# A change to a kernel

A Trainium2 kernel in Tile for eight cores. Each change is traced through the code before it is run; then its result is given, and at the end why.

## The inputs

From the reference program:

~~~python
D_MODEL = 2048
BATCH = 1
SEQ = 256
DEPTH = 1
HEAD_DIM = 128
LRU_BLOCKS = 6
LRU_BD = 128
LRU_W = LRU_BLOCKS * LRU_BD
LRU_C = 8.0
CONV_W = 4
SWA_HEADS = 6
SWA_W = SWA_HEADS * HEAD_DIM
DILATED_PATTERNS = ((128, 1), (512, 4), (2048, 16))
SB_HEADS = 4
SB_W = SB_HEADS * HEAD_DIM
MIX_W = LRU_W + SWA_W + SB_W
IN_W = 2 * LRU_W + 3 * SWA_W + 3 * SB_W
Q_BLOCK = 128
REL_BUCKETS = 32
REL_MAX_DIST = 2048
PEER_HEADS = 8
PEER_NKEYS = 128
PEER_EXPERTS = PEER_NKEYS * PEER_NKEYS
PEER_DQ = 256
PEER_TOPK = 16
TOK_BLOCK = 128
NEG_INF = -1e30
EPS = 1e-6
kernel_name = "hybrid_lru_dilated_stickbreak_peer_block"
_drawn_inputs = setup_float32
def setup_float32(seed: int = 0) -> dict:
    key = jax.random.key(0)
    ks = jax.random.split(key, 24)
    D = D_MODEL
    f32 = jnp.float32
    def nrm(k, shape, s):
        return jax.random.normal(k, shape, f32) * s
    u = jax.random.uniform(ks[13], (DEPTH, LRU_W), f32, minval=0.9, maxval=0.999)
    sig = u ** (1.0 / LRU_C)
    lam = jnp.log(sig) - jnp.log1p(-sig)
    return {
        "x": nrm(ks[0], (BATCH, SEQ, D), 1.0),
        "c": nrm(ks[1], (BATCH, D), 1.0),
        "w_mod": nrm(ks[2], (DEPTH, D, 6 * D), 0.5 * D ** -0.5),
        "b_mod": nrm(ks[3], (DEPTH, 6 * D), 0.02),
        "norm_mix": 1.0 + nrm(ks[4], (DEPTH, D), 0.02),
        "norm_ffn": 1.0 + nrm(ks[5], (DEPTH, D), 0.02),
        "w_in": nrm(ks[6], (DEPTH, D, IN_W), D ** -0.5),
        "conv_w": nrm(ks[7], (DEPTH, CONV_W, LRU_W), CONV_W ** -0.5),
        "conv_b": nrm(ks[8], (DEPTH, LRU_W), 0.02),
        "lru_w_rec": nrm(ks[9], (DEPTH, LRU_BLOCKS, LRU_BD, LRU_BD), LRU_BD ** -0.5),
        "lru_b_rec": nrm(ks[10], (DEPTH, LRU_W), 0.02),
        "lru_w_in": nrm(ks[11], (DEPTH, LRU_BLOCKS, LRU_BD, LRU_BD), LRU_BD ** -0.5),
        "lru_b_in": nrm(ks[12], (DEPTH, LRU_W), 0.02),
        "lru_lambda": lam,
        "rel_bias": nrm(ks[14], (REL_BUCKETS, SWA_HEADS), 0.1),
        "gnorm_lru": 1.0 + nrm(ks[15], (DEPTH, LRU_W), 0.02),
        "gnorm_swa": 1.0 + nrm(ks[16], (DEPTH, SWA_W), 0.02),
        "gnorm_sb": 1.0 + nrm(ks[17], (DEPTH, SB_W), 0.02),
        "w_out": nrm(ks[18], (DEPTH, MIX_W, D), MIX_W ** -0.5),
        "peer_wq": nrm(ks[19], (DEPTH, D, PEER_HEADS * PEER_DQ), D ** -0.5),
        "peer_subkeys": nrm(ks[20], (DEPTH, PEER_HEADS, 2, PEER_NKEYS, PEER_DQ // 2), (PEER_DQ // 2) ** -0.5),
        "peer_u": nrm(ks[21], (DEPTH, PEER_EXPERTS, D), D ** -0.5),
        "peer_v": nrm(ks[22], (DEPTH, PEER_EXPERTS, D), 1.0),
        "final_norm": 1.0 + nrm(ks[23], (D,), 0.02),
    }
def setup_float32(seed=0):
    import zlib
    import numpy as np
    out = dict(_drawn_inputs(seed))
    spreads = {}
    factors = {'norm_mix': 3.73,
     'conv_b': 2.819,
     'lru_b_rec': 31.574,
     'lru_b_in': 24.613,
     'rel_bias': 3.337,
     'gnorm_lru': 96.27,
     'gnorm_swa': 99.625,
     'gnorm_sb': 124.255,
     'final_norm': 23.201,
     'norm_ffn': 18.718}
    for name, (base, spread) in spreads.items():
        noise = np.random.default_rng([zlib.crc32(name.encode()), seed]).standard_normal(out[name].shape)
        drawn = base * np.exp(spread * noise) if base else spread * noise
        out[name] = jnp.asarray(drawn.astype(out[name].dtype))
    for name, factor in factors.items():
        out[name] = (out[name] * factor).astype(out[name].dtype)
    return out
def setup_inputs():
    return {k: jnp.asarray(v).astype(jnp.bfloat16) for k, v in setup_float32(0).items()}
~~~

## The kernel

This version passes the check below. Parts that the changes do not touch are left out, as marked.

~~~python
import numpy as np
import concourse.bass as bass
from concourse import mybir
from concourse.kernels.custom_comms.mesh import (
    tile_mesh_allgather_device,
    tile_mesh_alltoall_device,
    tile_mesh_reducescatter_device,
)
AF = mybir.ActivationFunctionType
ALU = mybir.AluOpType
BF = mybir.dt.bfloat16
F32 = mybir.dt.float32
U32 = mybir.dt.uint32
AX = mybir.AxisListType.X
GROUPS = [list(range(8))]
EPS = 1e-6
SCALE = 128.0 ** -0.5
def input_shard_spec():
    ax = ("core_a", "core_b", "hbm")
    return {
        "w_out": (None, None, ax),
        "peer_wq": (None, None, ax),
        "peer_subkeys": (None, ax, None, None, None),
        "peer_u": (None, ax, None),
        "peer_v": (None, ax, None),
# ... lines 26 to 32 left out
    mult = (d <= 128).astype(int) + ((d % 4 == 0) & (d <= 512)) + ((d % 16 == 0) & (d <= 2048))
# ... lines 34 to 38 left out
def kernel(tc, ins, outs):
    nc = tc.nc
    V, S, P, T = nc.vector, nc.scalar, nc.gpsimd, nc.tensor
    pid = nc.partition_id()
    isB = pid >= 6
    n6 = nc.s_assert_within(pid - isB * 2, 0, 5)
    p2 = nc.s_assert_within((pid - 6) * isB, 0, 1)
# ... lines 46 to 50 left out
    c_iota = nc.inline_tensor(np.tile(np.arange(128, dtype=np.float32), (128, 1)), name="c_iota")
    c_onehot = nc.inline_tensor(onehot_np, name="c_onehot")
    c_maskrow = nc.inline_tensor(maskrow_np, name="c_maskrow")
    c_sbmask = nc.inline_tensor(sbmask_np, name="c_sbmask")
    from contextlib import ExitStack
    es = ExitStack()
    with es:
        cst = es.enter_context(tc.sbuf_pool(name="cst", bufs=1))
        ps = es.enter_context(tc.psum_pool(name="ps", bufs=1))
        dr = es.enter_context(tc.tile_pool(name="dr", bufs=1, space=bass.MemoryType.DRAM))
        def bank(name="mm", bufs=6):
            return ps.tile([128, 512], F32, name="mm", tag="mm", bufs=bufs)
        def tbank():
            return ps.tile([128, 1024], BF, name="tp", tag="tp", bufs=2)
        ident = cst.tile([128, 128], F32, name="ident")
        identb = cst.tile([128, 128], BF, name="identb")
        iota = cst.tile([128, 128], F32, name="iota")
        iotab = cst.tile([128, 128], BF, name="iotab")
        ones = cst.tile([128, 128], F32, name="ones")
        onesb = cst.tile([128, 1], BF, name="onesb")
        mhalf = cst.tile([128, 8], F32, name="mhalf")
        zeros = cst.tile([128, 256], F32, name="zeros")
        par0 = cst.tile([32, 128], BF, name="par0")
        par = cst.tile([32, 128], BF, name="par")
        pv = cst.tile([128, 64], F32, name="pv")
        V.memset(par[:], 0.0)
        V.memset(ones[:], 1.0)
# ... lines 78 to 89 stand in the diff
            return ap.rearrange("(r p) -> r p", p=128)
        D = nc.sync.dma_start
# ... lines 92 to 104 stand in the diff
        G_(out=par[27:29, :], in_=ins["gnorm_sb"][0, bass.ds(p2 * 256, 256)].rearrange("(r p) -> r p", p=128))
        G_(out=par[12:14, :], in_=ins["norm_ffn"][0, bass.ds(pid * 256, 256)].rearrange("(r p) -> r p", p=128))
# ... lines 107 to 129 stand in the diff
                    d.ins, flight[-depth].ins.name,
                    mybir.DependencyInfo(mybir.DependencyClass.Sync, mybir.DependencyReason.DATA),
                    reason="pace",
                )
            flight.append(d)
            return d
# ... lines 136 to 150 stand in the diff
                bulk(wzs[i][:, kk:kk + 4, :, :], win[:, kk:kk + 4, bass.ds(offB[i], 256)].rearrange("p k (a c) -> p k a c", a=2),
                     cond=isB, cond_hint=False)
# ... lines 153 to 176 stand in the diff
        cth = cst.tile([128, 16], F32, name="cth")
        cs2 = cst.tile([128, 16, 2], BF, name="cs2")
        S.activation(cth[:], col(0, 16), AF.Tanh, scale=0.5)
        V.scalar_tensor_tensor(csf[:], cth[:], 1.0, col(0, 16), ALU.add, ALU.mult)
        V.tensor_scalar(csf[:], csf[:], 0.5, None, ALU.mult)
        V.tensor_copy(cs2[:, :, 0], csf[:])
        V.tensor_tensor(cs2[:, :, 1], csf[:], cs2[:, :, 0], ALU.subtract)
        def mod_piece(w, ns, base, dst):
            mp = bank()
            for s in range(ns):
                for j in range(2):
                    o = (s * 2 + j) * 2
                    for k in range(16):
                        T.matmul(mp[:, o:o + 2], w[s][:, k, j * 128:(j + 1) * 128], cs2[:, k, :],
                                 start=(k == 0), stop=(k == 15))
            t = cst.tile([128, ns * 2], F32, name=f"modt{base}")
# ... lines 193 to 206 stand in the diff
            V.tensor_scalar(t[:], ss, 1.0 / nd, EPS, ALU.mult, ALU.add)
# ... lines 208 to 217 stand in the diff
        for tb in range(2):
# ... lines 219 to 225 stand in the diff
                k = k2 * 2 + kk
                for tb in range(2):
                    o = b[:, kk * 256 + tb * 128:kk * 256 + (tb + 1) * 128]
                    T.matmul(o, xt[:, tb, k * 128:(k + 1) * 128], dg[:, tb, 0, :], start=True, stop=False)
# ... lines 230 to 236 stand in the diff
            hf = early.tile([128, 256], F32, name="hf", tag="hf", bufs=4)
            S.activation(hf[:], xnTs[k // 8][:, k % 8, :], AF.Identity, scale=Af[:, k:k + 1], bias=Bf[:, k:k + 1])
# ... lines 239 to 268 stand in the diff
        V.tensor_scalar(sp[:, 2:3], sp[:, 0:1], 4.0, None, ALU.mult)
# ... lines 270 to 276 stand in the diff
            tpb = tbank()
            for s2 in range(blocks):
                T.transpose(tpb[:, s2 * 128:(s2 + 1) * 128], prob[:, s2 * 128:(s2 + 1) * 128], identb[:])
            pT = early.tile([128, 256], BF, name="pT", tag="pT", bufs=3)
            V.tensor_copy(pT[:, 0:blocks * 128], tpb[:, 0:blocks * 128])
            for s2 in range(blocks):
                T.matmul(dst_ps, vN[:, vsel, s2, :], pT[:, s2 * 128:(s2 + 1) * 128],
                         start=(s2 == 0), stop=(s2 == blocks - 1))
# ... lines 285 to 305 stand in the diff
            xcb = early.tile([128, 256], BF, name="xcb")
            V.tensor_copy(xcb[:], xc)
# ... lines 308 to 313 stand in the diff
            S.activation(a_, thr, AF.Exp, scale=sp[:, 1:2], bias=sp[:, 1:2])
            V.scalar_tensor_tensor(gx, thi, 1.0, xc, ALU.add, ALU.mult)
# ... lines 316 to 336 stand in the diff
                V.reduce_max(st[:, 0:1], L[:, 0:n], AX)
                V.tensor_scalar(st[:, 1:2], st[:, 0:1], -1.0, None, ALU.mult)
                S.activation(L[:, 0:n], L[:, 0:n], AF.Exp, bias=st[:, 1:2], accum_out=st[:, 2:3])
                V.reciprocal(st[:, 3:4], st[:, 2:3])
                Pn = early.tile([128, 256], BF, name=f"Pn{tb}")
                V.tensor_scalar(Pn[:, 0:n], L[:, 0:n], st[:, 3:4], None, ALU.mult)
                pv_mm(Pn, 0, ybp[:, tb * 128:(tb + 1) * 128], tb + 1)
            S.activation(ysq[:, 2:4, :].rearrange("p a b -> p (a b)"), ybp[:, 0:256], AF.Square)
            V.tensor_scalar(yab[:, 1, :], ybp[:, 0:256], col(53), None, ALU.mult)
        with role.Else():
            zq, zk, zv = bank(), bank(), bank()
            for i in range(2):
                zT(wt(i), zq[:, i * 256:(i + 1) * 256])
            for i in range(2):
# ... lines 351 to 357 stand in the diff
            S.copy(vN[:].rearrange("p a b c -> p (a b c)"), zv[:])
            for i in range(2):
                ycp = bank()
                for tb in range(2):
                    n = (tb + 1) * 128
                    lc = bank()
                    T.matmul(lc[:, 0:n], qc[:, i * 256 + tb * 128:i * 256 + (tb + 1) * 128], kc[:, i * 256:i * 256 + n], start=True, stop=True)
                    om, cp = fA[2 * (2 * i + tb)], fA[2 * (2 * i + tb) + 1]
                    S.activation(om[:, 0:n], lc[:, 0:n], AF.Tanh, scale=0.5 * SCALE)
                    V.tensor_scalar(om[:, 0:n], om[:, 0:n], -0.5, 0.5, ALU.mult, ALU.add)
                    V.tensor_tensor(om[:, 0:n], om[:, 0:n], sbm[:, tb, 0:n], ALU.max)
                    V.memset(cp[:, n:n + 1], 1.0)
                    V.tensor_tensor_scan(cp[:, 0:n][:, ::-1], om[:, 0:n][:, ::-1], zeros[:, 0:n], 1.0, ALU.mult, ALU.add)
                    Ab = early.tile([128, 256], BF, name="Ab", tag="Ab", bufs=2)
                    V.tensor_tensor(Ab[:, 0:n], cp[:, 1:n + 1], cp[:, 0:n], ALU.subtract)
                    pv_mm(Ab, i, ycp[:, tb * 128:(tb + 1) * 128], tb + 1)
                S.activation(ysq[:, 2 * i:2 * i + 2, :].rearrange("p a b -> p (a b)"), ycp[:, 0:256], AF.Square)
                V.tensor_scalar(yab[:, i, :], ycp[:, 0:256], col(59 + i), None, ALU.mult)
# ... lines 376 to 390 stand in the diff
            b = bank()
            for j in range(2):
                d = cst.tile([128, 128], F32, name="dgt", tag="dgt", bufs=2)
                V.tensor_scalar(d[:], ident[:], c2[:, j:j + 1], None, ALU.mult)
                T.matmul(b[:, j * 128:(j + 1) * 128], ones[:], d[:], start=True, stop=True)
            r = cst.tile([128, 256], F32, name=name)
            S.copy(r[:], b[:, 0:256])
            return r
        g1b = row_bcast(mine2[:, 0:2], "g1b")
# ... lines 400 to 408 stand in the diff
            V.reduce_sum(gs[:, 1, tb:tb + 1], yssall[:, 0:6, 2 + tb], AX)
            V.reduce_sum(gs[:, 2, tb:tb + 1], yssall[:, 6:8, :].rearrange("p r (a t) -> p t r a", t=2)[:, tb], mybir.AxisListType.XY)
        V.tensor_scalar(gs[:, 2, :], gs[:, 2, :], 768.0 / 512.0, None, ALU.mult)
        gr = rstd_of(gs[:].rearrange("p a b -> p (a b)"), 6, 768, "gr")
        x1 = cst.tile([128, 2, 256], F32, name="x1")
        x1s = cst.tile([128, 2], F32, name="x1s")
        ob_c = bank()
        for tb in range(2):
            ob = bank()
            for r in range(6):
                T.matmul(ob[:, 0:256], yaball[:, r, 0, tb * 128:(tb + 1) * 128], wo[:, r, :], start=(r == 0), stop=(r == 5))
            for r in range(6):
                T.matmul(ob[:, 256:512], yaball[:, r, 1, tb * 128:(tb + 1) * 128], wo[:, 6 + r, :], start=(r == 0), stop=(r == 5))
            for h in range(4):
                T.matmul(ob_c[:, tb * 256:(tb + 1) * 256], yaball[:, 6 + h // 2, h % 2, tb * 128:(tb + 1) * 128], wo[:, 12 + h, :], start=(h == 0), stop=(h == 3))
            mx = late0.tile([128, 256], F32, name="mx", tag="mx", bufs=2)
            V.tensor_scalar(mx[:], ob[:, 0:256], gr[:, tb:tb + 1], None, ALU.mult)
            V.scalar_tensor_tensor(mx[:], ob[:, 256:512], gr[:, 2 + tb:3 + tb], mx[:], ALU.mult, ALU.add)
            V.scalar_tensor_tensor(mx[:], ob_c[:, tb * 256:(tb + 1) * 256], gr[:, 4 + tb:5 + tb], mx[:], ALU.mult, ALU.add)
            V.tensor_tensor(mx[:], mx[:], g1b[:], ALU.mult)
            V.tensor_tensor(x1[:, tb, :], mx[:], xs[:, tb, :], ALU.add)
            S.activation(mx[:], x1[:, tb, :], AF.Square, accum_out=x1s[:, tb:tb + 1])
        x1sall = cst.tile([128, 8, 2], F32, name="x1sall")
        tile_mesh_allgather_device(tc, x1sall[:], x1s[:], "R p f -> S p R f", replica_groups=GROUPS)
        x1t = cst.tile([128, 2], F32, name="x1t")
        V.reduce_sum(x1t[:], x1sall[:].rearrange("p r f -> p f r"), AX)
        x1r = rstd_of(x1t[:], 2, 2048, "x1r")
        h2 = late0.tile([128, 2, 256], BF, name="h2")
        h2T = late0.tile([128, 2, 256], BF, name="h2T")
        for tb in range(2):
# ... lines 439 to 481 stand in the diff
                act_ps[0] = bank()
            ap_ = act_ps[0]
            for k in range(16):
                T.matmul(ap_[:, (e % 2) * 256:(e % 2 + 1) * 256], uTs[e // 2][:, e % 2, k, :], h2k[:, k, :], start=(k == 0), stop=(k == 15))
            if e % 2:
                S.activation(actg[:, e - 1:e + 1, :].rearrange("p a b -> p (a b)"), ap_[:], AF.Gelu_apprx_tanh)
        rt = es.enter_context(tc.sbuf_pool(name="rt", bufs=1))
        skT = rt.tile([128, 2, 128], F32, name="skT")
        tps = tbank()
        for cc in range(2):
            T.transpose(tps[:, cc * 128:(cc + 1) * 128], sk[:, cc, :], identb[:])
        V.tensor_copy(skT[:].rearrange("p a b -> p (a b)"), tps[:, 0:256])
        qp = bank()
        for cc in range(2):
            for k in range(16):
                T.matmul(qp[:, cc * 256:(cc + 1) * 256], wq[:, k, cc * 128:(cc + 1) * 128], h2k[:, k, :], start=(k == 0), stop=(k == 15))
        qT = rt.tile([128, 2, 256], F32, name="qT")
        V.tensor_copy(qT[:].rearrange("p a b -> p (a b)"), qp[:])
        scp = bank()
        for tb in range(2):
            for cc in range(2):
                i = tb * 2 + cc
# ... lines 504 to 513 stand in the diff
        for i in range(4):
            s2 = rt.tile([128, 128], F32, name="s2", tag="s2", bufs=2)
            V.max(v16[:, i, 0:8], sc[:, i, :])
            V.match_replace(s2[:], v16[:, i, 0:8], sc[:, i, :], -1e30)
# ... lines 518 to 521 left out
        cand = rt.tile([128, 2, 256], F32, name="cand")
        best = rt.tile([128, 2, 16], F32, name="best")
        pos = rt.tile([128, 2, 16], U32, name="pos")
        for tb in range(2):
            V.tensor_tensor(cand[:, tb, :].rearrange("p (a b) -> p a b", b=16),
                            v16[:, 2 * tb, :].unsqueeze(2).to_broadcast([128, 16, 16]),
                            v16[:, 2 * tb + 1, :].unsqueeze(1).to_broadcast([128, 16, 16]), ALU.add)
            c2 = rt.tile([128, 256], F32, name="c2", tag="c2", bufs=2)
# ... lines 530 to 534 left out
        ab = rt.tile([128, 2, 2, 16], U32, name="ab")
        abf = rt.tile([128, 2, 2, 16], F32, name="abf")
# ... lines 537 to 539 left out
        nb = rt.tile([128, 2, 2], F32, name="nb")
        lst = rt.tile([128, 3, 2, 16], BF, name="lst")
        ge = rt.tile([128, 2, 16], F32, name="ge")
        V.tensor_scalar(nb[:, 0, :], best[:, :, 0], -1.0, None, ALU.mult)
        for tb in range(2):
            S.activation(ge[:, tb, :], best[:, tb, :], AF.Exp, bias=nb[:, 0, tb:tb + 1], accum_out=nb[:, 1, tb:tb + 1])
        rz = rt.tile([128, 2], F32, name="rz")
        V.reciprocal(rz[:], nb[:, 1, :])
        for tb in range(2):
            V.tensor_scalar(lst[:, 2, tb, :], ge[:, tb, :], rz[:, tb:tb + 1], None, ALU.mult)
        for cc in range(2):
            for tb in range(2):
                ohg = rt.tile([128, 16, 16], F32, name="ohg", tag="ohg", bufs=2)
                V.tensor_tensor(ohg[:], abf[:, cc, tb, :].unsqueeze(2).to_broadcast([128, 16, 16]),
                                iota[:, 0:16].unsqueeze(1).to_broadcast([128, 16, 16]), ALU.is_equal)
                V.tensor_tensor(ohg[:], ohg[:], i16f[:, 2 * tb + cc, :].unsqueeze(1).to_broadcast([128, 16, 16]), ALU.mult)
                with nc.allow_low_precision("indices below 128 are exact"):
                    V.reduce_sum(lst[:, cc, tb, :], ohg[:], AX)
        lp = tbank()
# ... lines 559 to 574 stand in the diff
                oh2 = rt.tile([128, 4, 128], BF, name="oh2", tag="oh2", bufs=3)
                gh1 = rt.tile([128, 4, 128], BF, name="gh1", tag="gh1", bufs=3)
            V.tensor_scalar(oh2[:, t % 4, :], iotab[:], lrf[:, 1, t:t + 1], None, ALU.is_equal)
            V.tensor_scalar(gh1[:, t % 4, :], iotab[:], lrf[:, 0, t:t + 1], lrf[:, 2, t:t + 1], ALU.is_equal, ALU.mult)
            T.matmul(gb[:, (t % 4) * 128:(t % 4 + 1) * 128], oh2[:, t % 4, :], gh1[:, t % 4, :], start=True, stop=True)
            if t % 4 == 3:
# ... lines 581 to 629 stand in the diff
~~~

## The check

Each version is built for the chip and then run in the instruction-level simulator with its race detector on. The run must end, and the outputs must be finite and agree with the reference within bounds. A version can fail by a data race, a semaphore race, a deadlock, NaN or inf, wrong values, a read of memory that it has not written, or a refusal by the build. The simulator fills memory that was never written with NaN and refuses most reads of bytes that still belong to an earlier tile. Tile gives a tile its slot at its first write; tiles of one tag take their slots in the order in which the code first writes them, while other ready work may be reordered; a deadlock over slots is found when the kernel is built.

## Change 1, to the kernel above

~~~diff
--- before.py
+++ after.py
@@ -78,12 +78,12 @@
         V.memset(onesb[:], 1.0)
         V.memset(mhalf[:], -0.5)
         V.memset(zeros[:], 0.0)
-        l8p = es.enter_context(tc.sbuf_pool(name="l8p", bufs=5))
-        b8p = es.enter_context(tc.sbuf_pool(name="b8p", bufs=8))
-        def L8(shape, dt=BF):
-            return l8p.tile(shape, dt, name="l8", tag="l8")
-        def B8(shape, dt=BF, tag="b8", bufs=8):
-            return b8p.tile(shape, dt, name=tag, tag=tag, bufs=bufs)
+        l8p = es.enter_context(tc.sbuf_pool(name="l8p", bufs=1))
+        b8p = es.enter_context(tc.sbuf_pool(name="b8p", bufs=1))
+        def SL(slot, shape, dt=BF):
+            return b8p.tile(shape, dt, name=f"s{slot}", tag=f"s{slot}", bufs=1)
+        def LL(slot, shape, dt=BF):
+            return l8p.tile(shape, dt, name=f"l{slot}", tag=f"l{slot}", bufs=1)
         early_cm = tc.sbuf_pool(name="early", bufs=1)
         early = early_cm.__enter__()
         def rows(ap, n):
@@ -92,13 +92,23 @@
         D(out=par0[0:16, :], in_=rows(ins["c"][0], 16))
         D(out=par0[16:32, :], in_=rows(ins["norm_mix"][0], 16))
         D(out=ident[:], in_=c_ident[:, :])
-        xt = L8([128, 2, 2048])
+        xt = LL(0, [128, 2, 2048])
         wmod = ins["w_mod"][0].rearrange("(k p) (s c) -> p k s c", p=128, s=6)
         bmod = ins["b_mod"][0].rearrange("(s c) -> s c", s=6)
         G_ = P.dma_start
-        G_(out=par[0:12, :], in_=bmod[:, bass.ds(pid * 256, 256)].rearrange("s (r p) -> s r p", p=128))
         wrec = cst.tile([128, 128], BF, name="wrec")
         wgin = cst.tile([128, 128], BF, name="wgin")
+        sbm = early.tile([128, 2, 256], F32, name="sbm")
+        relb = cst.tile([32, 1], BF, name="relb")
+        ohb = early.tile([32, 512], BF, name="ohb")
+        mrow = early.tile([1, 512], F32, name="mrow")
+        flip = cst.tile([128, 128], F32, name="flip")
+        sk = cst.tile([128, 2, 128], BF, name="sk")
+        xs = cst.tile([128, 2, 256], BF, name="xs")
+        G_(out=ohb[:], in_=c_onehot[:, :])
+        G_(out=mrow[:], in_=c_maskrow[:, :])
+        G_(out=relb[:], in_=ins["rel_bias"][:, bass.ds(n6, 1)])
+        G_(out=par[0:12, :], in_=bmod[:, bass.ds(pid * 256, 256)].rearrange("s (r p) -> s r p", p=128))
         for i, nm in enumerate(("conv_b", "lru_b_rec", "lru_b_in", "lru_lambda", "gnorm_lru", "gnorm_swa")):
             G_(out=par[16 + i:17 + i, :], in_=ins[nm][0:1, bass.ds(n6 * 128, 128)])
         G_(out=par[23:27, :], in_=ins["conv_w"][0, :, bass.ds(n6 * 128, 128)])
@@ -107,23 +117,9 @@
         G_(out=par[14:16, :], in_=ins["final_norm"][bass.ds(pid * 256, 256)].rearrange("(r p) -> r p", p=128))
         G_(out=wrec[:], in_=ins["lru_w_rec"][0, bass.ds(n6, 1), :, :].rearrange("o j k -> (o j) k"))
         G_(out=wgin[:], in_=ins["lru_w_in"][0, bass.ds(n6, 1), :, :].rearrange("o j k -> (o j) k"))
-        sbm = early.tile([128, 2, 256], F32, name="sbm")
-        relb = cst.tile([32, 1], BF, name="relb")
-        ohb = early.tile([32, 512], BF, name="ohb")
-        mrow = early.tile([1, 512], F32, name="mrow")
-        flip = cst.tile([128, 128], F32, name="flip")
-        sk = cst.tile([128, 2, 128], BF, name="sk")
-        xs = cst.tile([128, 2, 256], BF, name="xs")
-        G_(out=relb[:], in_=ins["rel_bias"][:, bass.ds(n6, 1)])
-        G_(out=ohb[:], in_=c_onehot[:, :])
-        G_(out=mrow[:], in_=c_maskrow[:, :])
         G_(out=flip[:], in_=c_flip[:, :])
-        G_(out=sbm[:], in_=c_sbmask[:, :, :].rearrange("t p s -> p t s"))
-        G_(out=iota[:], in_=c_iota[:, :])
-        G_(out=sk[:], in_=ins["peer_subkeys"][0, 0].rearrange("c k d -> k c d"))
-        G_(out=xs[:], in_=ins["x"][0].rearrange("(t p) d -> p t d", p=128)[:, :, bass.ds(pid * 256, 256)])
         flight = []
-        def bulk(out, in_, depth=3, **kw):
+        def bulk(out, in_, depth=4, **kw):
             d = nc.sync.dma_start(out=out, in_=in_, **kw)
             if len(flight) >= depth:
                 tc.add_manual_dep(
@@ -136,15 +132,15 @@
         for tb in range(2):
             for q in range(2):
                 bulk(xt[:, tb, q * 1024:(q + 1) * 1024], ins["x"][0, tb * 128:(tb + 1) * 128, q * 1024:(q + 1) * 1024])
-        def load_mod(s, **kw):
-            w = B8([128, 16, 256], **kw)
+        def load_mod(s, tl):
+            w = tl([128, 16, 256])
             for kk in range(0, 16, 4):
                 bulk(w[:, kk:kk + 4, :], wmod[:, kk:kk + 4, s, bass.ds(pid * 256, 256)])
             return w
-        wm1 = [load_mod(s, tag="u8", bufs=2) for s in range(2)]
+        wm1 = [load_mod(s, lambda sh, s=s: SL(s, sh)) for s in range(2)]
         win = ins["w_in"][0].rearrange("(k p) c -> p k c", p=128)
-        wzs = [B8([128, 16, 2, 128], tag="n8", bufs=3) for _ in range(3)]
-        offA = [n6 * 128 + 768, n6 * 128, n6 * 128 + 1536, n6 * 128 + 2304, n6 * 128 + 3072]
+        wzs = [SL(6 + i, [128, 16, 2, 128]) for i in range(3)]
+        offA = [n6 * 128, n6 * 128 + 1536, n6 * 128 + 2304, n6 * 128 + 768, n6 * 128 + 3072]
         offB = [p2 * 256 + 3840, p2 * 256 + 4352, p2 * 256 + 4864]
         for i in range(3):
             for kk in range(0, 16, 4):
@@ -153,24 +149,31 @@
         for m in range(5):
             for kk in range(0, 16, 8):
                 bulk(wzs[m // 2][:, kk:kk + 8, m % 2, :], win[:, kk:kk + 8, bass.ds(offA[m], 128)], cond=(pid < 6))
-        wo = L8([128, 16, 256])
+        wo = LL(1, [128, 16, 256])
         wov = ins["w_out"][0].rearrange("(k p) c -> p k c", p=128)
         for kk in range(0, 16, 4):
             bulk(wo[:, kk:kk + 4, :], wov[:, kk:kk + 4, :])
-        wm2 = [load_mod(s) for s in range(2, 5)]
-        wq = L8([128, 16, 256])
+        wm2 = [load_mod(2, lambda sh: SL(12, sh)), load_mod(3, lambda sh: SL(0, sh)), load_mod(4, lambda sh: LL(4, sh))]
+        uv = ins["peer_u"][0].rearrange("(e p) d -> p e d", p=128)
+        vw = ins["peer_v"][0].rearrange("(e p) d -> p e d", p=128)
+        uTs, uns, vvs = {}, {}, {}
+        def load_pair(dst, slot, src, pr):
+            dst[pr] = SL(slot, [128, 2, 2048])
+            for e2 in range(2):
+                for hf_ in range(2):
+                    bulk(dst[pr][:, e2, hf_ * 1024:(hf_ + 1) * 1024], src[:, pr * 2 + e2, hf_ * 1024:(hf_ + 1) * 1024])
+        for pr in range(3):
+            load_pair(uns, 9 + pr, uv, pr)
+        wq = LL(2, [128, 16, 256])
         wqv = ins["peer_wq"][0].rearrange("(k p) c -> p k c", p=128)
         for kk in range(0, 16, 4):
             bulk(wq[:, kk:kk + 4, :], wqv[:, kk:kk + 4, :])
-        wm2.append(load_mod(5))
+        msched = tc.manual_schedule(engines={mybir.EngineType.PE})
+        msched.__enter__()
         V.tensor_copy(identb[:], ident[:])
-        V.tensor_copy(iotab[:], iota[:])
         pt0 = tbank()
         T.transpose(pt0[:, 0:32], par0[:], identb[0:32, 0:32])
         V.tensor_copy(pv[:, 0:32], pt0[:, 0:32])
-        pt = tbank()
-        T.transpose(pt[:, 0:32], par[:], identb[0:32, 0:32])
-        V.tensor_copy(pv[:, 32:64], pt[:, 0:32])
         def col(i, n=1):
             return pv[:, i:i + n]
         csf = cst.tile([128, 16], F32, name="csf")
@@ -193,14 +196,23 @@
             v = mp[:, 0:ns * 4].rearrange("p (a b) -> p a b", b=2)
             V.tensor_tensor(t[:], v[:, :, 0], pv[:, base:base + ns * 2], ALU.add)
             V.tensor_tensor(dst, v[:, :, 1], t[:], ALU.add)
-        mine = cst.tile([128, 4], F32, name="mine")
-        mod_piece(wm1, 2, 32, mine[:])
-        modall = cst.tile([128, 8, 4], F32, name="modall")
-        tile_mesh_allgather_device(tc, modall[:], mine[:], "R p f -> S p R f", replica_groups=GROUPS)
-        Acol = cst.tile([128, 8, 2], F32, name="Acol")
-        Bcol = cst.tile([128, 8, 2], F32, name="Bcol")
-        V.scalar_tensor_tensor(Acol[:], modall[:, :, 2:4], 1.0, col(16, 16).rearrange("p (a b) -> p a b", b=2), ALU.add, ALU.mult)
-        V.tensor_copy(Bcol[:], modall[:, :, 0:2])
+        def f32t(name, shape, pool=early):
+            return pool.tile(shape, F32, name=name)
+        bb = bank()
+        T.matmul(bb[0:1, :], relb[:], ohb[:], start=True, stop=True)
+        V.tensor_tensor(mrow[:], bb[0:1, :], mrow[:], ALU.add)
+        bscr = dr.tile([1, 512], F32, name="bscr")
+        G_(out=bscr[:], in_=mrow[:])
+        M = f32t("M", [128, 2, 256])
+        Mr = f32t("Mr", [128, 2, 256])
+        for tb in range(2):
+            base = bscr[:]
+            src = bass.AP(tensor=base.tensor, offset=base.offset + 128 - tb * 128, ap=[[1, 128], [1, 256]])
+            G_(out=Mr[:, tb, :], in_=src)
+        G_(out=iota[:], in_=c_iota[:, :])
+        G_(out=sbm[:], in_=c_sbmask[:, :, :].rearrange("t p s -> p t s"))
+        G_(out=xs[:], in_=ins["x"][0].rearrange("(t p) d -> p t d", p=128)[:, :, bass.ds(pid * 256, 256)])
+        G_(out=sk[:], in_=ins["peer_subkeys"][0, 0].rearrange("c k d -> k c d"))
         def rstd_of(ss, width, nd, name):
             t = cst.tile([128, width], F32, name=name + "v")
             r = cst.tile([128, width], F32, name=name)
@@ -208,10 +220,11 @@
             P.tensor_tensor(r[:], t[:], mhalf[:, 0:width], ALU.pow)
             return r
         xss = cst.tile([128, 2], F32, name="xss")
-        hhi = B8([128, 16, 256])
+        hhi = SL(4, [128, 16, 256])
+        xsq2 = hhi[:].rearrange("p a b -> p (a b)")[:, 2048:4096]
         xsq = hhi[:].rearrange("p a b -> p (a b)")[:, 0:2048]
-        for tb in range(2):
-            S.activation(xsq, xt[:, tb, :], AF.Square, accum_out=xss[:, tb:tb + 1])
+        S.activation(xsq, xt[:, 0, :], AF.Square, accum_out=xss[:, 0:1])
+        V.scalar_tensor_tensor(xsq2, xt[:, 1, :], 1.0, xt[:, 1, :], ALU.mult, ALU.mult, accum_out=xss[:, 1:2])
         xr = rstd_of(xss[:], 2, 2048, "xr")
         dgf = early.tile([128, 2, 128], F32, name="dgf")
         dg = early.tile([128, 2, 2, 128], BF, name="dg")
@@ -219,7 +232,7 @@
             V.tensor_scalar(dgf[:, tb, :], ident[:], xr[:, tb:tb + 1], None, ALU.mult)
             V.tensor_copy(dg[:, tb, 0, :], dgf[:, tb, :])
             V.tensor_tensor(dg[:, tb, 1, :], dgf[:, tb, :], dg[:, tb, 0, :], ALU.subtract)
-        xnTs = [B8([128, 8, 256], F32) for _ in range(2)]
+        xnTs = [SL(2 + i, [128, 8, 256], F32) for i in range(2)]
         for k2 in range(8):
             b = bank()
             for kk in range(2):
@@ -230,7 +243,22 @@
                     T.matmul(o, xt[:, tb, k * 128:(k + 1) * 128], dg[:, tb, 1, :], start=False, stop=True)
             dst = xnTs[k2 // 4][:, (k2 % 4) * 2:(k2 % 4) * 2 + 2, :].rearrange("p a b -> p (a b)")
             (S.copy if k2 % 2 else V.tensor_copy)(dst, b[:])
-        hlo = B8([128, 16, 256])
+        pt = tbank()
+        T.transpose(pt[:, 0:32], par[:], identb[0:32, 0:32])
+        V.tensor_copy(pv[:, 32:64], pt[:, 0:32])
+        V.tensor_copy(iotab[:], iota[:])
+        mine = cst.tile([128, 4], F32, name="mine")
+        mod_piece(wm1, 2, 32, mine[:])
+        modall = cst.tile([128, 8, 4], F32, name="modall")
+        tile_mesh_allgather_device(tc, modall[:], mine[:], "R p f -> S p R f", replica_groups=GROUPS)
+        Acol = cst.tile([128, 8, 2], F32, name="Acol")
+        Bcol = cst.tile([128, 8, 2], F32, name="Bcol")
+        V.scalar_tensor_tensor(Acol[:], modall[:, :, 2:4], 1.0, col(16, 16).rearrange("p (a b) -> p a b", b=2), ALU.add, ALU.mult)
+        V.tensor_copy(Bcol[:], modall[:, :, 0:2])
+        mb = bank()
+        T.matmul(mb[:], flip[:], Mr[:].rearrange("p a b -> p (a b)"), start=True, stop=True)
+        S.copy(M[:].rearrange("p a b -> p (a b)"), mb[:])
+        hlo = SL(5, [128, 16, 256])
         Af = Acol[:].rearrange("p a b -> p (a b)")
         Bf = Bcol[:].rearrange("p a b -> p (a b)")
         for k in range(16):
@@ -239,30 +267,14 @@
             V.tensor_scalar(hhi[:, k, :], xnTs[k // 8][:, k % 8, :], Af[:, k:k + 1], Bf[:, k:k + 1], ALU.mult, ALU.add)
             P.tensor_tensor(hlo[:, k, :], hf[:], hhi[:, k, :], ALU.subtract)
         def zT(w, o, lo=None):
-            src = hhi if lo is None else hlo
+            src = hlo if lo else hhi
             for k in range(16):
-                T.matmul(o, w[:, k, :], src[:, k, :], start=(k == 0 and lo is None), stop=(k == 15 and lo is not False))
+                T.matmul(o, w[:, k, :], src[:, k, :], start=(k == 0 and not lo), stop=(k == 15 and lo is not False))
         def zN(w, o):
             for tb in range(2):
                 for k in range(16):
                     T.matmul(o[:, tb * 128:(tb + 1) * 128], hhi[:, k, tb * 128:(tb + 1) * 128], w[:, k, :],
                              start=(k == 0), stop=(k == 15))
-        def f32t(name, shape, pool=early):
-            return pool.tile(shape, F32, name=name)
-        bb = bank()
-        T.matmul(bb[0:1, :], relb[:], ohb[:], start=True, stop=True)
-        V.tensor_tensor(mrow[:], bb[0:1, :], mrow[:], ALU.add)
-        bscr = dr.tile([1, 512], F32, name="bscr")
-        S.dma_start(out=bscr[:], in_=mrow[:])
-        M = f32t("M", [128, 2, 256])
-        Mr = f32t("Mr", [128, 2, 256])
-        for tb in range(2):
-            base = bscr[:]
-            src = bass.AP(tensor=base.tensor, offset=base.offset + 128 - tb * 128, ap=[[1, 128], [1, 256]])
-            S.dma_start(out=Mr[:, tb, :], in_=src)
-        mb = bank()
-        T.matmul(mb[:], flip[:], Mr[:].rearrange("p a b -> p (a b)"), start=True, stop=True)
-        S.copy(M[:].rearrange("p a b -> p (a b)"), mb[:])
         sp = cst.tile([128, 4], F32, name="sp")
         S.activation(sp[:, 0:1], col(51), AF.Softplus, scale=-1.0)
         V.tensor_scalar(sp[:, 1:2], sp[:, 0:1], -4.0, None, ALU.mult)
@@ -270,7 +282,8 @@
         hb = cst.tile([128, 2], F32, name="hb")
         V.tensor_scalar(hb[:], pv[:, 49:51], 0.5, None, ALU.mult)
         ysq = early.tile([128, 4, 128], BF, name="ysq")
-        yab = cst.tile([128, 2, 256], BF, name="yab")
+        yabx = cst.tile([128, 260], F32, name="yabx")
+        yab = yabx[:, 0:256].bitcast(BF).rearrange("p (a f) -> p a f", a=2)
         vN = early.tile([128, 2, 2, 128], BF, name="vN")
         fA = [f32t(f"fA{i}", [128, 264]) for i in range(11)]
         def pv_mm(prob, vsel, dst_ps, blocks):
@@ -285,21 +298,12 @@
         def wt(m):
             return wzs[m // 2][:, :, m % 2, :]
         with tc.If(pid < 6) as role:
-            z_l = bank()
-            zT(wt(0), z_l[:, 256:512])
-            zT(wt(1), z_l[:, 0:256])
-            z_b = bank()
-            zT(wt(2), z_b[:, 0:256], lo=None)
-            zT(wt(3), z_b[:, 256:512], lo=None)
-            z_b2 = bank()
-            for i in range(2):
-                for k in range(16):
-                    T.matmul(z_b2[:, i * 256:(i + 1) * 256], wt(2 + i)[:, k, :], hlo[:, k, :], start=(k == 0), stop=(k == 15))
-            z_v = bank()
-            zN(wt(4), z_v[:, 0:256])
+            z_l, z_b, z_v = bank(), bank(), bank()
+            zT(wt(0), z_l[:, 0:256])
+            zT(wt(1), z_b[:, 0:256], lo=False)
+            zT(wt(1), z_b[:, 0:256], lo=True)
             xc, thr, thi, a_, tl, gx, u_, gg = (t[:, 0:256] for t in fA[0:8])
             xa = z_l[:, 0:256]
-            S.activation(gg, z_l[:, 256:512], AF.Gelu_apprx_tanh)
             V.tensor_scalar(xc, xa, col(58), col(48), ALU.mult, ALU.add)
             for sft in range(1, 4):
                 V.scalar_tensor_tensor(xc[:, sft:], z_l[:, 0:256 - sft], col(58 - sft), xc[:, sft:], ALU.mult, ALU.add)
@@ -308,6 +312,19 @@
             gp = bank()
             T.matmul(gp[:, 0:256], wrec[:], xcb[:], start=True, stop=True)
             T.matmul(gp[:, 256:512], wgin[:], xcb[:], start=True, stop=True)
+            qkT = f32t("qkT", [128, 512])
+            S.copy(qkT[:, 0:256], z_b[:, 0:256])
+            zT(wt(2), z_b[:, 256:512], lo=False)
+            zT(wt(2), z_b[:, 256:512], lo=True)
+            V.tensor_copy(qkT[:, 256:512], z_b[:, 256:512])
+            zT(wt(3), z_l[:, 256:512])
+            lbs = []
+            for tb in range(2):
+                n = (tb + 1) * 128
+                lb = bank()
+                T.matmul(lb[:, 0:n], qkT[:, tb * 128:(tb + 1) * 128], qkT[:, 256:256 + n], start=True, stop=True)
+                lbs.append(lb)
+            zN(wt(4), z_v[:, 0:256])
             S.activation(thr, gp[:, 0:256], AF.Tanh, scale=0.5, bias=hb[:, 0:1])
             S.activation(tl, thr, AF.Tanh, scale=sp[:, 2:3], bias=sp[:, 2:3])
             S.activation(thi, gp[:, 256:512], AF.Tanh, scale=0.5, bias=hb[:, 1:2])
@@ -316,21 +333,17 @@
             V.tensor_tensor(u_, a_, a_, ALU.mult)
             V.scalar_tensor_tensor(u_, u_, 1.0, tl, ALU.add, ALU.mult)
             S.activation(u_, u_, AF.Sqrt)
+            S.activation(gg, z_l[:, 256:512], AF.Gelu_apprx_tanh)
             V.scalar_tensor_tensor(u_, u_, 0.5, gx, ALU.mult, ALU.mult)
             V.tensor_tensor_scan(xc, a_, u_, 0.0, ALU.mult, ALU.add)
             V.tensor_tensor(gx, xc, gg, ALU.mult)
             S.activation(ysq[:, 0:2, :].rearrange("p a b -> p (a b)"), gx, AF.Square)
             V.tensor_scalar(yab[:, 0, :], gx, col(52), None, ALU.mult)
-            qkT = f32t("qkT", [128, 512])
-            zbl = f32t("zbl", [128, 512])
             S.copy(vN[:, 0, :, :].rearrange("p b c -> p (b c)"), z_v[:, 0:256])
-            S.copy(zbl[:], z_b2[:])
-            V.tensor_tensor(qkT[:], z_b[:], zbl[:], ALU.add)
             ybp = bank()
             for tb in range(2):
                 n = (tb + 1) * 128
-                lb = bank()
-                T.matmul(lb[:, 0:n], qkT[:, tb * 128:(tb + 1) * 128], qkT[:, 256:256 + n], start=True, stop=True)
+                lb = lbs[tb]
                 L = fA[8 + tb]
                 st = f32t(f"st{tb}", [128, 4])
                 V.scalar_tensor_tensor(L[:, 0:n], lb[:, 0:n], SCALE, M[:, tb, 0:n], ALU.mult, ALU.add)
@@ -351,7 +364,7 @@
                 zT(wt(2 + i), zk[:, i * 256:(i + 1) * 256])
             for i in range(2):
                 zN(wt(4 + i), zv[:, i * 256:(i + 1) * 256])
-            qc = f32t("qc", [128, 512])
+            qc = f32t("qkT", [128, 512])
             kc = f32t("kc", [128, 512])
             V.tensor_copy(qc[:], zq[:])
             S.copy(kc[:], zk[:])
@@ -376,15 +389,13 @@
         sp_ = bank()
         for i in range(4):
             T.matmul(sp_[:, i:i + 1], ysq[:, i, :], onesb[:], start=True, stop=True)
-        yss = cst.tile([128, 4], F32, name="yss")
-        V.tensor_copy(yss[:], sp_[:, 0:4])
-        yssall = cst.tile([128, 8, 4], F32, name="yssall")
-        late0 = cst
-        yaball = L8([128, 8, 2, 256])
-        tile_mesh_allgather_device(tc, yssall[:], yss[:], "R p f -> S p R f", replica_groups=GROUPS)
-        tile_mesh_allgather_device(tc, yaball[:], yab[:], "R p a f -> S p R a f", replica_groups=GROUPS)
+        V.tensor_copy(yabx[:, 256:260], sp_[:, 0:4])
+        yabx_all = LL(3, [128, 8, 260], F32)
+        yaball = yabx_all[:, :, 0:256].bitcast(BF).rearrange("p r (a f) -> p r a f", a=2)
+        tile_mesh_allgather_device(tc, yabx_all[:], yabx[:], "R p f -> S p R f", replica_groups=GROUPS)
         mine2 = cst.tile([128, 6], F32, name="mine2")
         mod_piece(wm2[:3], 3, 36, mine2[:])
+        wm3 = [load_mod(5, lambda sh: SL(12, sh))]
         A2c = cst.tile([128, 2], F32, name="A2c")
         V.scalar_tensor_tensor(A2c[:], mine2[:, 4:6], 1.0, col(44, 2), ALU.add, ALU.mult)
         def row_bcast(c2, name):
@@ -400,9 +411,22 @@
         B2b = row_bcast(mine2[:, 2:4], "B2b")
         A2b = row_bcast(A2c[:], "A2b")
         fnb = row_bcast(col(46, 2), "fnb")
-        mine3 = cst.tile([128, 2], F32, name="mine3")
-        mod_piece(wm2[3:], 1, 42, mine3[:])
-        g2b = row_bcast(mine3[:], "g2b")
+        yssall = cst.tile([128, 8, 4], F32, name="yssall")
+        late0 = cst
+        V.tensor_copy(yssall[:], yabx_all[:, :, 256:260])
+        def u_transpose(e):
+            if e % 2 == 0:
+                uTs[e // 2] = SL(e // 2, [128, 2, 16, 128])
+            un = uns[e // 2][:, e % 2, :]
+            for half in range(2):
+                tpb = tbank()
+                for kk in range(8):
+                    k = half * 8 + kk
+                    T.transpose(tpb[:, kk * 128:(kk + 1) * 128], un[:, k * 128:(k + 1) * 128], identb[:])
+                dst = uTs[e // 2][:, e % 2, half * 8:(half + 1) * 8, :].rearrange("p a b -> p (a b)")
+                S.copy(dst, tpb[:])
+            if e % 2 and e // 2 + 3 < 8:
+                load_pair(uns, 9 + (e // 2) % 3, uv, e // 2 + 3)
         gs = cst.tile([128, 3, 2], F32, name="gs")
         for tb in range(2):
             V.reduce_sum(gs[:, 0, tb:tb + 1], yssall[:, 0:6, tb], AX)
@@ -439,43 +463,20 @@
             t = late0.tile([128, 256], F32, name="h2t", tag="h2t", bufs=2)
             V.scalar_tensor_tensor(t[:], x1[:, tb, :], x1r[:, tb:tb + 1], A2b[:], ALU.mult, ALU.mult)
             V.tensor_tensor(h2[:, tb, :], t[:], B2b[:], ALU.add)
+        for e in range(0, 4):
+            u_transpose(e)
         tph = tbank()
         for j in range(2):
             for tb in range(2):
                 T.transpose(tph[:, j * 256 + tb * 128:j * 256 + (tb + 1) * 128], h2[:, tb, j * 128:(j + 1) * 128], identb[:])
         V.tensor_copy(h2T[:].rearrange("p a b -> p (a b)"), tph[:, 0:512])
-        h2all = L8([128, 8, 2, 256])
+        h2all = LL(4, [128, 8, 2, 256])
         tile_mesh_allgather_device(tc, h2all[:], h2T[:], "R p a f -> S p R a f", replica_groups=GROUPS)
         early_cm.__exit__(None, None, None)
+        for e in range(4, 6):
+            u_transpose(e)
         h2k = h2all[:].rearrange("p r a f -> p (r a) f")
-        msched = tc.manual_schedule(engines={mybir.EngineType.PE})
-        msched.__enter__()
-        uTs, vvs = [], []
-        uv = ins["peer_u"][0].rearrange("(e p) d -> p e d", p=128)
-        vw = ins["peer_v"][0].rearrange("(e p) d -> p e d", p=128)
-        uns = []
-        for e in range(16):
-            if e % 2 == 0:
-                uns.append(B8([128, 2, 2048], tag="n8", bufs=3))
-            for hf_ in range(2):
-                bulk(uns[-1][:, e % 2, hf_ * 1024:(hf_ + 1) * 1024], uv[:, e, hf_ * 1024:(hf_ + 1) * 1024])
-        def u_transpose(e):
-            if e % 2 == 0:
-                uTs.append(B8([128, 2, 16, 128], tag="u8", bufs=2))
-            un = uns[e // 2][:, e % 2, :]
-            for half in range(2):
-                tpb = tbank()
-                for kk in range(8):
-                    k = half * 8 + kk
-                    T.transpose(tpb[:, kk * 128:(kk + 1) * 128], un[:, k * 128:(k + 1) * 128], identb[:])
-                dst = uTs[e // 2][:, e % 2, half * 8:(half + 1) * 8, :].rearrange("p a b -> p (a b)")
-                S.copy(dst, tpb[:])
-        for e in range(16):
-            if e % 2 == 0:
-                vvs.append(B8([128, 2, 2048]))
-            for hf_ in range(2):
-                bulk(vvs[e // 2][:, e % 2, hf_ * 1024:(hf_ + 1) * 1024], vw[:, e, hf_ * 1024:(hf_ + 1) * 1024])
-        actg = L8([128, 16, 256])
+        actg = LL(0, [128, 16, 256])
         act_ps = {}
         def expert_act(e):
             if e % 2 == 0:
@@ -504,10 +505,19 @@
                 T.matmul(scp[:, i * 128:(i + 1) * 128], qT[:, cc, tb * 128:(tb + 1) * 128], skT[:, cc, :], start=True, stop=True)
         sc = rt.tile([128, 4, 128], F32, name="sc")
         V.tensor_copy(sc[:].rearrange("p a b -> p (a b)"), scp[:])
-        for e in range(8):
-            u_transpose(e)
-            if e:
-                expert_act(e - 1)
+        mine3 = cst.tile([128, 2], F32, name="mine3")
+        mod_piece(wm3, 1, 42, mine3[:])
+        g2b = row_bcast(mine3[:], "g2b")
+        load_pair(vvs, 8, vw, 0)
+        def step(e):
+            if e + 6 < 16:
+                u_transpose(e + 6)
+            expert_act(e)
+            nxt = {4: (1, 12), 5: (2, 11), 6: (3, 0), 7: (4, 9), 8: (5, 1), 9: (6, 10), 10: (7, 2)}.get(e)
+            if nxt:
+                load_pair(vvs, nxt[1], vw, nxt[0])
+        for e in range(5):
+            step(e)
         v16 = rt.tile([128, 4, 16], F32, name="v16")
         i16 = rt.tile([128, 4, 16], U32, name="i16")
         i16f = rt.tile([128, 4, 16], F32, name="i16f")
@@ -559,16 +569,15 @@
         for s in range(3):
             for tb in range(2):
                 T.transpose(lp[0:16, s * 256 + tb * 128:s * 256 + (tb + 1) * 128], lst[:, s, tb, :], identb[:])
-        for e in range(8, 14):
-            u_transpose(e)
-            expert_act(e - 1)
+        for e in range(5, 8):
+            step(e)
         lT = rt.tile([16, 3, 256], BF, name="lT")
         V.tensor_copy(lT[:].rearrange("p a b -> p (a b)"), lp[0:16, 0:768])
         lr = rt.tile([128, 3, 32], BF, name="lr")
         tile_mesh_alltoall_device(tc, lr[:], lT[:], "R k s (S t) -> S (R k) s t", replica_groups=GROUPS)
         lrf = rt.tile([128, 3, 32], F32, name="lrf")
         V.tensor_copy(lrf[:], lr[:])
-        gsd = L8([128, 8, 16, 32])
+        gsd = LL(1, [128, 8, 16, 32])
         for t in range(32):
             if t % 4 == 0:
                 gb = bank()
@@ -581,49 +590,56 @@
                 (S.copy if t % 8 == 7 else V.tensor_copy)(
                     gsd[:, :, :, t - 3:t + 1].rearrange("p s i t -> p t (s i)"),
                     gb[:].rearrange("p (t x) -> p t x", t=4))
-        for e in range(14, 16):
-            u_transpose(e)
-        grc = L8([128, 8, 16, 32])
+                if t // 4 in (1, 2, 4, 5):
+                    step({1: 8, 2: 9, 4: 10, 5: 11}[t // 4])
+        grc = LL(2, [128, 8, 16, 32])
         tile_mesh_alltoall_device(tc, grc[:], gsd[:], "R p S i t -> S p R i t", replica_groups=GROUPS)
-        for e in range(13, 16):
-            expert_act(e)
+        for e in range(12, 16):
+            step(e)
         for e in range(16):
             V.tensor_tensor(actg[:, e, :].rearrange("p (r t) -> p r t", t=32), actg[:, e, :].rearrange("p (r t) -> p r t", t=32),
                             grc[:, :, e, :], ALU.mult)
-        ypart = L8([128, 2, 2048])
+        ypart = LL(3, [128, 2, 2048])
         yr = rt.tile([128, 2, 256], BF, name="yr")
-        for tb in range(2):
-            if tb == 0:
-                ybs = [bank() for _ in range(4)]
-                for e in range(16):
-                    for dc in range(4):
-                        T.matmul(ybs[dc][:], actg[:, e, 0:128], vvs[e // 2][:, e % 2, dc * 512:(dc + 1) * 512], start=(e == 0), stop=(e == 15))
-            for dc in range(4):
-                if tb:
-                    yb_ = bank()
-                    for e in range(16):
-                        T.matmul(yb_[:], actg[:, e, 128:256], vvs[e // 2][:, e % 2, dc * 512:(dc + 1) * 512], start=(e == 0), stop=(e == 15))
-                else:
-                    yb_ = ybs[dc]
-                (S.copy if dc % 2 else V.tensor_copy)(ypart[:, tb, dc * 512:(dc + 1) * 512], yb_[:])
-            tile_mesh_reducescatter_device(tc, yr[:, tb, :], ypart[:, tb, :], "R p (S d) -> S p d", replica_groups=GROUPS, op=ALU.add)
-        msched.__exit__(None, None, None)
+        oall = LL(4, [128, 2, 8, 256])
         fss = rt.tile([128, 2], F32, name="fss")
-        for tb in range(2):
+        ov = outs[0][0].rearrange("(t p) (r d) -> p t r d", p=128, r=8)
+        def vcols(e, h, q):
+            return vvs[e // 2][:, e % 2, :].rearrange("p (s h c) -> p h s c", h=2, c=128)[:, h, q * 4:(q + 1) * 4, :]
+        def rs(tb, h):
+            src = ypart[:, tb, :].rearrange("p (h x) -> p h x", h=2)
+            tile_mesh_reducescatter_device(tc, yr[:, tb, h * 128:(h + 1) * 128], src[:, h, :], "R p (S d) -> S p d", replica_groups=GROUPS, op=ALU.add)
+        def finish_block(tb):
             t = rt.tile([128, 256], F32, name="ft", tag="ft", bufs=2)
             V.tensor_tensor(t[:], yr[:, tb, :], g2b[:], ALU.mult)
             V.tensor_tensor(x1[:, tb, :], x1[:, tb, :], t[:], ALU.add)
             S.activation(t[:], x1[:, tb, :], AF.Square, accum_out=fss[:, tb:tb + 1])
-        fall = rt.tile([128, 8, 2], F32, name="fall")
-        tile_mesh_allgather_device(tc, fall[:], fss[:], "R p f -> S p R f", replica_groups=GROUPS)
-        ftt = rt.tile([128, 2], F32, name="ftt")
-        V.reduce_sum(ftt[:], fall[:].rearrange("p r f -> p f r"), AX)
-        fr = rstd_of(ftt[:], 2, 2048, "fr")
-        ofin = rt.tile([128, 2, 256], BF, name="ofin")
-        for tb in range(2):
-            V.scalar_tensor_tensor(ofin[:, tb, :], x1[:, tb, :], fr[:, tb:tb + 1], fnb[:], ALU.mult, ALU.mult)
-        oall = L8([128, 8, 2, 256])
-        tile_mesh_allgather_device(tc, oall[:], ofin[:], "R p t d -> S p R t d", replica_groups=GROUPS)
-        ov = outs[0][0].rearrange("(t p) (r d) -> p r t d", p=128, r=8)
-        for tb in range(2):
-            nc.sync.dma_start(out=ov[:, :, tb, :], in_=oall[:, :, tb, :])
+            fall = rt.tile([128, 8, 1], F32, name=f"fall{tb}")
+            tile_mesh_allgather_device(tc, fall[:], fss[:, tb:tb + 1], "R p f -> S p R f", replica_groups=GROUPS)
+            ftt = rt.tile([128, 1], F32, name=f"ftt{tb}")
+            V.reduce_sum(ftt[:], fall[:].rearrange("p r f -> p f r"), AX)
+            fr = rstd_of(ftt[:], 1, 2048, f"fr{tb}")
+            ofin = rt.tile([128, 256], BF, name=f"ofin{tb}")
+            V.scalar_tensor_tensor(ofin[:], x1[:, tb, :], fr[:], fnb[:], ALU.mult, ALU.mult)
+            tile_mesh_allgather_device(tc, oall[:, tb, :, :], ofin[:], "R p d -> S p R d", replica_groups=GROUPS)
+            nc.sync.dma_start(out=ov[:, tb, :, :], in_=oall[:, tb, :, :])
+        ybs = [bank() for _ in range(4)]
+        for e in range(16):
+            for q in range(4):
+                T.matmul(ybs[q][:], actg[:, e, 0:128], vcols(e, q // 2, q % 2), start=(e == 0), stop=(e == 15))
+        for q in range(4):
+            (S.copy if q % 2 else V.tensor_copy)(ypart[:, 0, q * 512:(q + 1) * 512], ybs[q][:])
+        rs(0, 0)
+        rs(0, 1)
+        yb1 = []
+        for q in range(4):
+            b = bank()
+            for e in range(16):
+                T.matmul(b[:], actg[:, e, 128:256], vcols(e, q // 2, q % 2), start=(e == 0), stop=(e == 15))
+            (S.copy if q % 2 else V.tensor_copy)(ypart[:, 1, q * 512:(q + 1) * 512], b[:])
+            if q == 0:
+                finish_block(0)
+            if q % 2:
+                rs(1, q // 2)
+        msched.__exit__(None, None, None)
+        finish_block(1)
~~~

### Trace

1. Hunks in order.
   - Pools: `L8`/`B8` become one-slot tags `s0..s12` (`SL`) and `l0..l4` (`LL`), bufs=1.
   - Gpsimd loads are reordered and some go later; `depth=4`.
   - `offA` is permuted, `wm2` goes to s12, s0, l4, and peer_u pairs are loaded early to s9..s11.
   - The PE manual schedule now starts before the first transpose.
   - The bias block (`bb`, `bscr`, `Mr`, `mb`) moves earlier and its DMAs go to gpsimd.
   - `xsq2` puts half of the square sum on Vector.
   - `zT` gets a real `lo`; q and k accumulate hi and lo in PSUM; `qkT` names a tile in both branches.
   - `yabx` joins yab and yss in one allgather; `wm3` is loaded late.
   - `u_transpose`/`step` are interleaved, `vvs` pairs go to freed slots, and the tail splits its reduce-scatters by half and its final gathers by block.

2. Slot histories, by code order of first writes.
   - s0: wm1[0], wm2[1], uTs[0], vvs[3]. s1: wm1[1], uTs[1], vvs[5]. s2: xnTs[0], uTs[2], vvs[7].
   - s3: xnTs[1], uTs[3]. s4: hhi, uTs[4]. s5: hlo, uTs[5]. s6 and s7: wzs, then uTs[6] and uTs[7]. s8: wzs[2], vvs[0].
   - s9: uns 0, 3, 6, vvs[4]. s10: uns 1, 4, 7, vvs[6]. s11: uns 2, 5, vvs[2]. s12: wm2[0], wm3, vvs[1].
   - l0: xt, actg. l1: wo, gsd. l2: wq, grc. l3: yabx_all, ypart. l4: wm2[2], h2all, oall.
   All eight vvs keys are given: 0 by the direct call, 1..7 by `nxt` at steps 4..10.

3. Does a load wait for a reader that needs a later load? wm2[1] into s0 waits for `mod_piece(wm1, ...)`. That needs wm1, cs2 and pv[:, 32:36], all from earlier DMAs, and PE reaches it after `pt0`, `bb`, the xn matmuls and `pt`; none needs wm2. wm3 into s12 waits for `mod_piece(wm2[:3], ...)`, whose inputs are queued before it. No cycle in the first half.

4. The expert pipeline by hand. `u_transpose(1)` reads uns[0], then loads pair 3 to s9; e=3 gives pair 4 in s10, e=5 pair 5 in s11. Step 0 transposes e=6 from uns[3]. Step 1, e=7, loads pair 6 in s9; step 3, e=9, loads pair 7 in s10. Step 5 transposes e=11 and then puts vvs[2] over uns[5] in s11. Step 7 transposes e=13, then vvs[4] takes s9. Step 9 transposes e=15, then vvs[6] takes s10. Step 10 puts vvs[7] in s2, whose uTs[2] was last read at expert 5. Each overwrite follows its last reader in program order, and the pacing edge only points back four bulk DMAs.

5. Are all steps run? range(5), 5..7, then t=7, 11, 19, 23 give 8, 9, 10, 11, then 12..15. Each once, in order, so `act_ps[0]` always pairs even with odd, and actg is filled before the grc product.

6. PSUM in the A branch: z_l, z_b, gp, lb0, lb1, z_v is six banks, and `ybp` is the seventh. Could it starve? z_l is freed by the Gelu reading `z_l[:, 256:512]`, gp by the two Tanh; neither needs ybp, so a slot frees. In the tail four `ybs` plus further `bank()` calls fit in six as the copies run. For tp, `lp` is freed by the `lT` copy, which needs no step.

7. Written bits. `lo=False` on wt(1): start at k=0, no stop; `lo=True`: hlo, no start, stop at k=15. So q sums hi and lo. Then wt(2) starts on `z_b[:, 256:512]`: the Trainium skill's PSUM page says this clears bits for the whole bank but not the data, and the q group is already complete. The k hi/lo pair runs with no other start in that bank. For z_l the gate group starts after x is finished. Reads of one half against PE writes to the other share a bank; Tile's bank tracker orders them.

8. Do weights match their use? offA is now x, q, k, gate, v; wt(0) feeds xa, wt(1) q, wt(2) k, wt(3) `gg`, wt(4) v. Against the old order 768, 0, 1536, 2304, 3072 each lands in the same role. `lbs` reads qkT only after both halves are copied.

9. Moved reads. `pv[:, 32:64]` is written by the moved `pt` copy; its first reader, `mod_piece(wm1, 2, 32, ...)`, comes after it. col(16,16) comes from pt0. `iotab` copies iota after its DMA, and is needed only at oh2. `yssall` is copied from the gather before `gs`. `sbm`, `xs`, `sk` are loaded before their users. `mrow` and ohb are loaded ahead of `bb`. Mr reads bscr up to index 128+127+255 = 510 of 512.

10. `yabx`: 256 fp32 columns viewed as 512 bf16, split 2 by 256; stats in 256:260. The gathered view has row pitch 260 words, and the bf16 view keeps it. A pair of finite bf16 values read as fp32 is finite, since the exponent is the high half's. l3 grows by 128 bytes, while early loses zbl and qc, so space is not the question.

11. `V.scalar_tensor_tensor(xsq2, ..., accum_out=xss[:, 1:2])`: does it sum? The Trainium skill does not say which reduction this form uses. A product reduction would wreck xr for tb=1. Sum is the natural reading but no printed line closes it, so it stays as risk. xsq and xsq2 are disjoint halves of hhi, and hhi's later writes follow both.

12. The tail layout. `vcols` views 2048 columns as (s h c), so ybs[q] holds h=q//2, s from (q%2)*4, 4 by 128 columns with step 256. ypart is h-major, and `rs(tb, h)` shards 1024 as S=8 by 128, into `yr[:, tb, h*128:...]`. Core S gets columns S*256+h*128+c, which is its own slice. For q=1 both quarters of h=0 are copied before `rs(1, 0)`; q=3 likewise. The moving operand is [128,4,128] against a 512-wide output: equal counts, within one bank.

13. `finish_block(0)` sits after q==0 and has no PE work. It needs g2b, made at `row_bcast(mine3[:], "g2b")` from wm3. fss, fall0 and fr0 are one column each; oall[:, 0] is written whole before its output DMA, and `ov` is "p t r d", matching oall's order. oall takes l4 after h2all's last matmul, at step 15.

14. The If/Else now lies inside `manual_schedule`. PE program order there has no backward dependency by steps 3 to 6; how the builder treats a branch in that block is not printed. `qkT` in both branches shares one slot, as any slot crossing between the branches must be handled by Tile's release tracking.

15. Weighing: no certain fault was found. The riskiest new access is the reuse of s9..s11 by vvs, closed by `if e + 6 < 16: u_transpose(e + 6)` standing before `load_pair(vvs, ...)` in `step`. Remaining doubt: the accumulator's operation and the builder's handling of the wider manual schedule, the latter a possible deadlock or refusal. The forecast is a pass.

Verdict before the run: it passes the check (chance of passing: 75 in 100).

### Result

The version passed the check.

## Why change 1 passed

A near version produced NaN or inf:

~~~text
concourse.bass_interp.WorkerFailure: Worker process crashed during simulation: 3 (exit code 1), 7 (exit code 1)
Worker 3 raised bass_rust.NonfiniteError: yabx_562 has 2 nan elements, 0.0030048076923076925%
(The other workers' errors are in this exception's `raised`, and on stderr.)
~~~

From that version to this one:

~~~diff
--- before.py
+++ after.py
@@ -283,6 +283,6 @@
         V.tensor_scalar(hb[:], pv[:, 49:51], 0.5, None, ALU.mult)
         ysq = early.tile([128, 4, 128], BF, name="ysq")
-        yabx = cst.tile([128, 520], BF, name="yabx")
-        yab = yabx[:, 0:512].rearrange("p (a f) -> p a f", a=2)
+        yabx = cst.tile([128, 260], F32, name="yabx")
+        yab = yabx[:, 0:256].bitcast(BF).rearrange("p (a f) -> p a f", a=2)
         vN = early.tile([128, 2, 2, 128], BF, name="vN")
         fA = [f32t(f"fA{i}", [128, 264]) for i in range(11)]
@@ -390,7 +390,7 @@
         for i in range(4):
             T.matmul(sp_[:, i:i + 1], ysq[:, i, :], onesb[:], start=True, stop=True)
-        V.tensor_copy(yabx[:, 512:520].bitcast(F32), sp_[:, 0:4])
-        yabx_all = LL(3, [128, 8, 520])
-        yaball = yabx_all[:, :, 0:512].rearrange("p r (a f) -> p r a f", a=2)
+        V.tensor_copy(yabx[:, 256:260], sp_[:, 0:4])
+        yabx_all = LL(3, [128, 8, 260], F32)
+        yaball = yabx_all[:, :, 0:256].bitcast(BF).rearrange("p r (a f) -> p r a f", a=2)
         tile_mesh_allgather_device(tc, yabx_all[:], yabx[:], "R p f -> S p R f", replica_groups=GROUPS)
         mine2 = cst.tile([128, 6], F32, name="mine2")
@@ -414,5 +414,5 @@
         yssall = cst.tile([128, 8, 4], F32, name="yssall")
         late0 = cst
-        V.tensor_copy(yssall[:], yabx_all[:, :, 512:520].bitcast(F32))
+        V.tensor_copy(yssall[:], yabx_all[:, :, 256:260])
         def u_transpose(e):
             if e % 2 == 0:
~~~

The place that could most easily have broken is the joined allgather, which carries bf16 activations and fp32 square sums in one tile. The simulator checks values for non-finite numbers in the dtype under which they are seen.

The near version declared `yabx = cst.tile([128, 520], BF, name="yabx")` and wrote the sums through `yabx[:, 512:520].bitcast(F32)`. Seen as bf16, each fp32 sum is two elements. Its low half is mantissa bits, and if bits 7 to 14 happen to be all ones it is NaN or inf. The message names `yabx_562`, 2 NaN elements and 0.0030048%, and 2 of 128 x 520 = 66560 is that percentage. The 128 x 4 = 512 low halves at about one in 256 would give about two. The reader that raised it is not named; likely it is the allgather's source read.

The passing line `yabx = cst.tile([128, 260], F32, name="yabx")` turns the view round. The sums are native fp32. Two packed bf16 values seen as fp32 take their exponent from the upper one, so finite activations stay finite. `yaball` bitcasts back to bf16 only in columns 0:256. The rule about what the simulator inspects comes from the message. The near version on a chip: not run.

The trace in hindsight. The forecast was right. Step 10 decided it: "A pair of finite bf16 values read as fp32 is finite, since the exponent is the high half's" is the very property that the near version lacked, though step 15 ranked the s9..s11 reuse as riskier.

Step 13 is false in "`fss, fall0 and fr0 are one column each`": `fss` is `rt.tile([128, 2], F32, name="fss")`, and only its slice `fss[:, tb:tb + 1]` has one column; `fall` is `[128, 8, 1]`, eight values per partition, one from each core. Step 9 is false in "needed only at oh2": `gh1` reads `iotab` too.

The pass settles step 11's doubt, that the accumulator of `xsq2` sums, and step 14's, that the branch builds inside the manual schedule. Both had rested on a guess.

To carry over. When a change packs data of two dtypes into one tile for a collective, check that every element is finite in the dtype of each view through which it is read: finite bf16 pairs seen as fp32 are, low halves of fp32 seen as bf16 need not be.
